# Phase B conv gate rebuilt from exp and reciprocal, with Pool setup reordered, the last normalisation moved to VectorE, and a deeper diagonal ring in phase C

A Trainium2 kernel in raw Bass, reviewed for correctness before it was run.

## The reference

~~~python
import jax, jax.numpy as jnp
from jax import lax
import numpy as np
D_MODEL = 1024
BATCH = 1
SEQ = 1024
DEPTH = 1
DEC_BATCH = 1
DEC_SEQ = 64
PAST_LEN = 128
CHUNK = 64
D_MIX = D_MODEL
D_ATTN = D_MIX // 2
D_CONV = D_MIX - D_ATTN
HEAD_DIM = 64
N_HEADS = D_ATTN // HEAD_DIM
CONV_WIDTH = 31
CONV_STATE = CONV_WIDTH - 1
Q_BLOCK = 128
PEER_HEADS = 8
PEER_NKEYS = 128
PEER_EXPERTS = PEER_NKEYS * PEER_NKEYS
PEER_QDIM = 256
PEER_HALF = PEER_QDIM // 2
PEER_TOPK = 16
PEER_TOK_BLOCK = 128
D_IN_PROJ = 3 * D_ATTN + N_HEADS + 2 * D_CONV
RMS_EPS = 1e-6
LN_EPS = 1e-5
kernel_name = 'hymba_conformer_fox_peer_stream_step'
def rms_norm(x, g):
    xf = x.astype(jnp.float32)
    y = xf * lax.rsqrt(jnp.mean(xf * xf, axis=-1, keepdims=True) + RMS_EPS)
    return (y * g.astype(jnp.float32)).astype(x.dtype)
def layer_norm(x, g, b):
    xf = x.astype(jnp.float32)
    mu = jnp.mean(xf, axis=-1, keepdims=True)
    xc = xf - mu
    var = jnp.mean(xc * xc, axis=-1, keepdims=True)
    y = xc * lax.rsqrt(var + LN_EPS) * g.astype(jnp.float32) + b.astype(jnp.float32)
    return y.astype(x.dtype)
def fox_attention(q, k, v, logf, k_past, v_past, logf_past):
    B, T, H, Dh = q.shape
    P = k_past.shape[1]
    L = P + T
    k_all = jnp.concatenate([k_past, k], axis=1).astype(jnp.float32)
    v_all = jnp.concatenate([v_past, v], axis=1).astype(jnp.float32)
    c_all = jnp.cumsum(jnp.concatenate([logf_past, logf], axis=1).astype(jnp.float32), axis=1)
    c_k = jnp.transpose(c_all, (0, 2, 1))
    key_pos = jnp.arange(L)
    qb = Q_BLOCK if T % Q_BLOCK == 0 else T
    nb = T // qb
    scale = HEAD_DIM ** -0.5
    q_blocks = jnp.transpose((q.astype(jnp.float32) * scale).reshape(B, nb, qb, H, Dh), (1, 0, 2, 3, 4))
    cq_blocks = jnp.transpose(c_all[:, P:].reshape(B, nb, qb, H), (1, 0, 3, 2))
    qpos_blocks = (P + jnp.arange(T)).reshape(nb, qb)
    def one_block(args):
        q_blk, cq, qpos = args
        s = jnp.einsum('bqhd,bkhd->bhqk', q_blk, k_all)
        s = s + cq[..., :, None] - c_k[:, :, None, :]
        s = jnp.where(key_pos[None, None, None, :] <= qpos[None, None, :, None], s, -jnp.inf)
        p = jax.nn.softmax(s, axis=-1)
        return jnp.einsum('bhqk,bkhd->bqhd', p, v_all)
    o = lax.map(one_block, (q_blocks, cq_blocks, qpos_blocks))
    return jnp.transpose(o, (1, 0, 2, 3, 4)).reshape(B, T, H * Dh).astype(q.dtype)
def conv_module(a, gate, conv_past, w_dw, b_dw, ln_g, ln_b):
    u = a * jax.nn.sigmoid(gate)
    u_full = jnp.concatenate([conv_past.astype(u.dtype), u], axis=1)
    y = lax.conv_general_dilated(u_full, w_dw[:, None, :].astype(u.dtype), window_strides=(1,),
                                 padding='VALID', dimension_numbers=('NWC', 'WIO', 'NWC'),
                                 feature_group_count=u.shape[-1])
    y = layer_norm(y + b_dw, ln_g, ln_b)
    return jax.nn.silu(y), u_full[:, -CONV_STATE:]
def peer_ffn(x, w_pq, sub_keys, u_emb, v_emb):
    B, T, D = x.shape
    n = B * T
    pad = (-n) % PEER_TOK_BLOCK
    xt = jnp.pad(x.reshape(n, D), ((0, pad), (0, 0)))
    nb = xt.shape[0] // PEER_TOK_BLOCK
    keys = sub_keys.astype(jnp.float32)
    def block(xb):
        t = xb.shape[0]
        q = (xb @ w_pq).astype(jnp.float32).reshape(t, PEER_HEADS, 2, PEER_HALF)
        s = jnp.einsum('thpd,phkd->thpk', q, keys)
        top_s, top_i = lax.top_k(s, PEER_TOPK)
        cand_s = (top_s[:, :, 0, :, None] + top_s[:, :, 1, None, :]).reshape(t, PEER_HEADS, PEER_TOPK * PEER_TOPK)
        cand_i = (top_i[:, :, 0, :, None] * PEER_NKEYS + top_i[:, :, 1, None, :]).reshape(t, PEER_HEADS, PEER_TOPK * PEER_TOPK)
        best_s, best_j = lax.top_k(cand_s, PEER_TOPK)
        expert = jnp.take_along_axis(cand_i, best_j, axis=-1)
        g = jax.nn.softmax(best_s, axis=-1)
        h = jnp.einsum('td,thkd->thk', xb, u_emb[expert])
        act = (g * jax.nn.gelu(h.astype(jnp.float32), approximate=False)).astype(xb.dtype)
        return jnp.einsum('thk,thkd->td', act, v_emb[expert])
    out = lax.map(block, xt.reshape(nb, PEER_TOK_BLOCK, D))
    return out.reshape(nb * PEER_TOK_BLOCK, D)[:n].reshape(B, T, D)
def hybrid_layer(x, k_past, v_past, logf_past, conv_past, g_mix, w_in, b_f, w_dw, b_dw, ln_g, ln_b,
                 w_out, g_ffn, w_pq, sub_keys, u_emb, v_emb):
    B, T, _ = x.shape
    h = rms_norm(x, g_mix)
    z = h @ w_in
    o1 = D_ATTN; o2 = 2 * D_ATTN; o3 = 3 * D_ATTN; o4 = o3 + N_HEADS; o5 = o4 + D_CONV
    q, k, v, f_logit, a, gate = jnp.split(z, [o1, o2, o3, o4, o5], axis=-1)
    q = q.reshape(B, T, N_HEADS, HEAD_DIM)
    k = k.reshape(B, T, N_HEADS, HEAD_DIM)
    v = v.reshape(B, T, N_HEADS, HEAD_DIM)
    logf = jax.nn.log_sigmoid((f_logit + b_f).astype(jnp.float32))
    attn = fox_attention(q, k, v, logf, k_past, v_past, logf_past)
    conv, conv_state = conv_module(a, gate, conv_past, w_dw, b_dw, ln_g, ln_b)
    x = x + jnp.concatenate([attn, conv], axis=-1) @ w_out
    x = x + peer_ffn(rms_norm(x, g_ffn), w_pq, sub_keys, u_emb, v_emb)
    return x, k, v, logf.astype(x.dtype), conv_state
def setup_inputs(seed: int = 0) -> dict:
    key = jax.random.key(seed)
    ks = jax.random.split(key, 24)
    f32 = jnp.float32
    nrm = lambda i, shape, s: jax.random.normal(ks[i], shape, f32) * s
    return {
        'x_prompt': nrm(0, (BATCH, SEQ, D_MODEL), 1.0),
        'x_sample': nrm(1, (DEC_BATCH, DEC_SEQ, D_MODEL), 1.0),
        'cache_k': nrm(2, (DEPTH, DEC_BATCH, PAST_LEN, N_HEADS, HEAD_DIM), 1.0),
        'cache_v': nrm(3, (DEPTH, DEC_BATCH, PAST_LEN, N_HEADS, HEAD_DIM), 1.0),
        'cache_logf': jax.nn.log_sigmoid(3.0 + nrm(4, (DEPTH, DEC_BATCH, PAST_LEN, N_HEADS), 0.5)),
        'state_conv': nrm(5, (DEPTH, DEC_BATCH, CONV_STATE, D_CONV), 0.5),
        'g_mix': 1.0 + nrm(6, (DEPTH, D_MODEL), 0.01),
        'w_in': nrm(7, (DEPTH, D_MODEL, D_IN_PROJ), D_MODEL ** -0.5),
        'b_f': 3.0 + nrm(8, (DEPTH, N_HEADS), 0.5),
        'w_dw': nrm(9, (DEPTH, CONV_WIDTH, D_CONV), CONV_WIDTH ** -0.5),
        'b_dw': nrm(10, (DEPTH, D_CONV), 0.01),
        'ln_g': 1.0 + nrm(11, (DEPTH, D_CONV), 0.01),
        'ln_b': nrm(12, (DEPTH, D_CONV), 0.01),
        'w_out': nrm(13, (DEPTH, D_MIX, D_MODEL), D_MIX ** -0.5),
        'g_ffn': 1.0 + nrm(14, (DEPTH, D_MODEL), 0.01),
        'w_pq': nrm(15, (DEPTH, D_MODEL, PEER_HEADS * PEER_QDIM), D_MODEL ** -0.5),
        'sub_keys': nrm(16, (DEPTH, 2, PEER_HEADS, PEER_NKEYS, PEER_HALF), PEER_HALF ** -0.5),
        'u_emb': nrm(17, (DEPTH, PEER_EXPERTS, D_MODEL), D_MODEL ** -0.5),
        'v_emb': nrm(18, (DEPTH, PEER_EXPERTS, D_MODEL), PEER_HEADS ** -0.5),
        'g_final': 1.0 + nrm(19, (D_MODEL,), 0.01),
    }
def reference(x_prompt, x_sample, cache_k, cache_v, cache_logf, state_conv, g_mix, w_in, b_f, w_dw, b_dw,
              ln_g, ln_b, w_out, g_ffn, w_pq, sub_keys, u_emb, v_emb, g_final):
    xp, xs = x_prompt, x_sample
    bp = xp.shape[0]
    kp_l, vp_l, fp_l, cp_l, ks_l, vs_l, fs_l, cs_l = [], [], [], [], [], [], [], []
    for l in range(DEPTH):
        w = (g_mix[l], w_in[l], b_f[l], w_dw[l], b_dw[l], ln_g[l], ln_b[l], w_out[l], g_ffn[l],
             w_pq[l], sub_keys[l], u_emb[l], v_emb[l])
        empty_kv = jnp.zeros((bp, 0, N_HEADS, HEAD_DIM), xp.dtype)
        empty_f = jnp.zeros((bp, 0, N_HEADS), jnp.float32)
        zero_conv = jnp.zeros((bp, CONV_STATE, D_CONV), xp.dtype)
        xp, kp, vp, fp, cp = hybrid_layer(xp, empty_kv, empty_kv, empty_f, zero_conv, *w)
        xs, ks_, vs_, fs_, cs_ = hybrid_layer(xs, cache_k[l], cache_v[l], cache_logf[l], state_conv[l], *w)
        kp_l.append(kp); vp_l.append(vp); fp_l.append(fp); cp_l.append(cp)
        ks_l.append(ks_); vs_l.append(vs_); fs_l.append(fs_); cs_l.append(cs_)
    y_prompt = rms_norm(xp, g_final)
    y_sample = rms_norm(xs, g_final)
    return (y_prompt, y_sample,
            jnp.stack(kp_l), jnp.stack(vp_l), jnp.stack(fp_l), jnp.stack(cp_l),
            jnp.stack(ks_l), jnp.stack(vs_l), jnp.stack(fs_l), jnp.stack(cs_l))
_drawn_inputs = setup_inputs
def setup_inputs(seed=0):
    import zlib
    import numpy as np
    out = dict(_drawn_inputs(seed))
    spreads = {}
    factors = {'cache_logf': 178.624,
     'g_mix': 4.077,
     'b_dw': 11.899,
     'ln_g': 25.58,
     'ln_b': 26.133,
     'g_ffn': 17.059,
     'g_final': 181.68,
     'cache_k': 3.908,
     'cache_v': 3.18}
    for name, (base, spread) in spreads.items():
        noise = np.random.default_rng([zlib.crc32(name.encode()), seed]).standard_normal(out[name].shape)
        drawn = base * np.exp(spread * noise) if base else spread * noise
        out[name] = __import__('jax').numpy.asarray(drawn.astype(out[name].dtype))
    for name, factor in factors.items():
        out[name] = (out[name] * factor).astype(out[name].dtype)
    return out
~~~

## The kernel before

This version passed the check below.

Parts that the change does not touch are left out, as marked.

~~~python
from contextlib import ExitStack
import numpy as np
import concourse.bass as bass
from concourse import mybir
F32 = mybir.dt.float32
U32 = mybir.dt.uint32
ALU = mybir.AluOpType
ACT = mybir.ActivationFunctionType
AX = mybir.AxisListType
P = 128
BANK = 512
MASKED = -1e30
RMS_EPS = 1e-6
LN_EPS = 1e-5
class Named:
    pass
class Chain:
    def __init__(self, eng, sem, base=0, held=None):
        self.eng, self.sem, self.base, self.n, self.held = eng, sem, base, 0, held
    def wait(self, sem, value):
        self.eng.wait_ge(sem, value)
        if self.held is not None:
            self.eng.sem_inc(self.held, 1)
    def link(self, ins):
        ins.then_inc(self.sem, 1)
        self.n += 1
        self.wait(self.sem, self.base + self.n)
    def at(self, base):
        self.base, self.n = base, 0
        return self
# ... lines 31 to 51 left out
def build(nc, x_prompt, x_sample, cache_k, cache_v, cache_logf, state_conv, g_mix, w_in, b_f, w_dw, b_dw,
# ... lines 53 to 62 left out
    d.x1 = nc.dram_tensor("x1_rows", (s.NB + 1, P, s.D), F32, kind="Internal").ap()
    d.xn2 = nc.dram_tensor("xn2_rows", (s.NB + 1, P, s.D), F32, kind="Internal").ap()
    with ExitStack() as ctx:
        g = Named()
        g.ident = ctx.enter_context(nc.sbuf_tensor("ident", [P, P], F32))
        g.neg_half = ctx.enter_context(nc.sbuf_tensor("neg_half", [P, 1], F32))
        g.ps = ctx.enter_context(nc.psum_tensor("ps", [P, 8, BANK], F32))
# ... lines 70 to 74 left out
def caches(nc, s, ctx):
    c = Named()
    def sb(name, shape):
        return ctx.enter_context(nc.sbuf_tensor(name, shape, F32))
# ... lines 79 to 87 left out
def phase_a(nc, s, d, g, c):
    with ExitStack() as ctx:
        def sb(name, shape):
            return ctx.enter_context(nc.sbuf_tensor(name, shape, F32))
        def sem(name):
            return ctx.enter_context(nc.semaphore(name))
        COLS = {}
# ... lines 95 to 98 left out
        ORDER = ("gate", "a", "f", "k", "q", "v")
        NPROJ = len(ORDER)
        HALO = s.TAPS - 1
# ... lines 102 to 127 left out
        NVEC = s.DCH + 3 * s.CCH
# ... lines 129 to 166 left out
        BLOCKS = s.NB + 1
        HB, GATE, A_, F_, Q_, K_, V_ = 0, 2, 3, 4, 5, 6, 7
        BANK_OF = {"gate": GATE, "a": A_, "f": F_, "q": Q_, "k": K_, "v": V_}
        KTB, UTB = 2, 0
        PAST = 1
        block = ctx.enter_context(nc.Block())
        @block.sync
        def _(sp):
            sp.dma_start(x[:, :], d.x_prompt[0, 0:P, :]).then_inc(x_here, 16)
            sp.dma_start(vecs[0:s.DCH, :], d.g_mix[0].rearrange("(c p) -> c p", p=P)).then_inc(small_here, 16)
            for i, v in enumerate((d.b_dw, d.ln_g, d.ln_b)):
                lo = s.DCH + i * s.CCH
# ... lines 179 to 181 left out
            sp.dma_start(bf[:, :], d.b_f[0].partition_broadcast(P)).then_inc(small_here, 16)
            sp.dma_start(k_aug[:, :, 0:s.HD], d.cache_k[0, 0]).then_inc(past_here, 16)
            sp.dma_start(logf_past[:, :], d.cache_logf[0, 0]).then_inc(past_here, 16)
            sp.dma_start(c.values[:, s.NB, :], d.cache_v[0, 0].rearrange("t h e -> t (h e)")).then_inc(past_here, 16)
# ... lines 186 to 189 left out
            def stores(b, kb, k_out, v_out, rows):
                sp.wait_ge(k_ready, b + 2)
                sp.dma_start(k_out, k_aug[0:rows, :, 0:s.HD]).then_inc(k_stored, 16)
                sp.wait_ge(v_ready, b + 2)
                sp.dma_start(v_out, c.values[0:rows, kb, :]).then_inc(v_stored, 16)
            def prompt_stores(b):
# ... lines 196 to 199 left out
                sp.wait_ge(k_ready, b + 2)
                sp.dma_start(k_rows[bass.ds(b * P, P)], k_aug[:, :, 0:s.HD]).then_inc(k_stored, 16)
                sp.wait_ge(v_ready, b + 2)
                sp.dma_start(v_rows[bass.ds(b * P, P), :], v).then_inc(v_stored, 16)
            sp.sem_inc(k_stored, 16)
            k_rows = d.k_prompt[0, 0]
            v_rows = d.v_prompt[0, 0].rearrange("t h e -> t (h e)")
            with sp.Fori(0, s.NB - 1) as b:
                sp.wait_ge(xn_ready, b + 1)
                sp.dma_start(x[:, :], d.x_prompt[0, bass.ds((b + 1) * P, P), :]).then_inc(x_here, 16)
                prompt_stores(b)
            sp.wait_ge(xn_ready, s.NB)
            sp.dma_start(x[0:s.TS, :], d.x_sample[0]).then_inc(x_here, 16)
            prompt_stores(s.NB - 1)
# ... lines 214 to 225 left out
        def _(pool):
            chain = Chain(pool, pool_chain, held=pool_held)
            chain.link(nc.gpsimd.memset(g.ident[:, :], 0.0))
            nc.gpsimd.affine_select(out=g.ident[:, :], in_=g.ident[:, :], compare_op=ALU.not_equal, fill=1.0,
                                    base=0, pattern=[[-1, P]], channel_multiplier=1).then_inc(consts, 1)
            nc.gpsimd.memset(g.neg_half[:, :], -0.5)
            chain.link(nc.gpsimd.memset(upto[:, :], 1.0))
            nc.gpsimd.affine_select(out=upto[:, :], in_=upto[:, :], compare_op=ALU.is_ge, fill=0.0,
                                    base=0, pattern=[[1, P]], channel_multiplier=-1).then_inc(consts, 1)
            chain.link(nc.gpsimd.memset(last_row[:, :], 0.0))
            nc.gpsimd.affine_select(out=last_row[:, :], in_=last_row[:, :], compare_op=ALU.not_equal, fill=1.0,
                                    base=1 - P, pattern=[[0, P]], channel_multiplier=1).then_inc(consts, 1)
            pool.wait_ge(past_here, 48)
            pool.wait_ge(cum_ready, 1)
            nc.gpsimd.tensor_scalar(k_aug[:, :, s.HD], cum_past[:, :], -1.0, None, ALU.mult).then_inc(kaug_ready, 1)
            SETUP_LINKS = chain.n
            LINKS = 3
# ... lines 243 to 256 left out
            def cum_columns(b, blk):
                chain.wait(cum_ready, PAST + b + 1)
                nc.gpsimd.tensor_copy(blk(c.cum), cum[:, :])
                chain.wait(kT_psum, PAST + b)
                nc.gpsimd.tensor_scalar(k_aug[:, :, s.HD], cum[:, :], -1.0, None, ALU.mult).then_inc(kaug_ready, 1)
            pool.sem_inc(logf_ready, 1)
            rms_scale(0)
# ... lines 264 to 274 left out
        def _(act):
# ... lines 276 to 288 left out
            def row_scale(b):
                act.wait_ge(x_here, 16 * (b + 1))
                chain.link(nc.scalar.activation(xn[:, :], x[:, :], ACT.Square, accum_out=ss[:, :]))
                nc.scalar.activation(ms[:, :], ss[:, :], ACT.Copy, bias=RMS_EPS, scale=1.0 / s.D).then_inc(ms_ready, 1)
            def normed(b):
                act.wait_ge(rstd_ready, b + 1)
                nc.scalar.mul(xn[:, :], x[:, :], rstd[:, 0:1]).then_inc(xn_ready, 1)
            def iteration(b, kb, q_dst, v_dst, prepare_next):
                act.wait_ge(setup_sb, 2)
# ... lines 298 to 304 left out
                act.wait_ge(u_ready, b + 1)
                nc.scalar.activation(sig[:, :], ps[:, GATE, :], ACT.Sigmoid).then_inc(sig_ready, 1)
                if prepare_next:
                    normed(b + 1)
                act.wait_ge(z_ready, b + 1)
                act.wait_ge(logf_ready, 2 * b + 1)
                chain.link(nc.scalar.activation(az[:, :], z[:, :], ACT.Abs))
                nc.scalar.activation(ez[:, :], az[:, :], ACT.Exp, scale=-1.0).then_inc(ez_ready, 1)
                act.wait_ge(ez_ready, b + 1)
                nc.scalar.activation(ln[:, :], ez[:, :], ACT.Ln, bias=1.0).then_inc(ln_ready, 1)
                act.wait_ge(proj_psum, NPROJ * b + 4)
                act.wait_ge(kT_psum, PAST + b)
                act.wait_ge(k_stored, 16 * b + 16)
                nc.scalar.copy(k_aug[:, :, 0:s.HD], ps[:, K_, :].rearrange("p (h e) -> p h e", e=s.HD)).then_inc(k_ready, 1)
                act.wait_ge(cum_psum, PAST + b + 1)
                act.wait_ge(kaug_ready, PAST + b)
                nc.scalar.copy(cum[:, :], ps[:, F_, s.H:2 * s.H]).then_inc(cum_ready, 1)
                act.wait_ge(proj_psum, NPROJ * b + 5)
                nc.scalar.mul(q_dst, ps[:, Q_, :], s.HD ** -0.5).then_inc(q_ready, 1)
                keys_out(PAST + b + 1, kb)
                act.wait_ge(proj_psum, NPROJ * b + 6)
# ... lines 326 to 331 left out
            SETUP_LINKS, LINKS = chain.n, 2
# ... lines 333 to 340 left out
        def _(pe):
            pe.wait_ge(consts, 3)
            pe.wait_ge(small_here, 16 * 7)
            for i in range(s.CCH):
# ... lines 345 to 356 left out
            def iteration(b, cum_before):
                pe.wait_ge(uT_ready, b + 1)
                pe.wait_ge(xn_ready, b + 1)
                for i in range(s.DCH):
                    ins = pe.transpose(ps[:, HB + i // 4, (i % 4) * P:(i % 4 + 1) * P], xn[:, i * P:(i + 1) * P], g.ident[:, :])
                    if i % 4 == 3:
                        ins.then_inc(hT_psum, 1)
                for name in ORDER:
# ... lines 365 to 376 left out
                    for i in range(s.DCH):
                        if name == "gate":
                            pe.wait_ge(hT_ready, s.DCH * b + i + 1)
                        if name == "v" and i == 0:
                            pe.wait_ge(logf_ready, 2 * b + 2)
# ... lines 382 to 398 left out
        def _(dve):
# ... lines 400 to 404 left out
            def iteration(b, y_of, rows, last):
                dve.wait_ge(proj_psum, NPROJ * b + 2)
                dve.wait_ge(sig_ready, b + 1)
                nc.vector.tensor_tensor(out=u[:, :], in0=ps[:, A_, :], in1=sig[:, :], op=ALU.mult).then_inc(u_ready, 1)
                dve.wait_ge(proj_psum, NPROJ * b + 3)
                nc.vector.tensor_tensor(out=z[:, :], in0=ps[:, F_, 0:s.H], in1=bf[:, :], op=ALU.add).then_inc(z_ready, 1)
                dve.wait_ge(uT_psum, b + 1)
                nc.vector.tensor_copy(uT[:, :, HALO:HALO + P], ps[:, UTB, :].rearrange("p (c t) -> p c t", t=P)).then_inc(uT_ready, 1)
                dve.wait_ge(uT_ready, b + 2)
                for j in range(s.TAPS):
                    for i in range(s.CCH):
# ... lines 416 to 418 left out
                        else:
                            dve.wait_ge(dve_chain, chain.base + chain.n - s.CCH + 1)
                            ins = nc.vector.scalar_tensor_tensor(out=dst, in0=src, scalar=tapsT[:, i, j:j + 1], in1=dst,
                                                                 op0=ALU.mult, op1=ALU.add)
                        ins.then_inc(dve_chain, 1)
                        chain.n += 1
                dve.wait_ge(dve_chain, chain.base + chain.n)
                if not last:
                    chain.link(nc.vector.tensor_copy(uT[:, :, 0:HALO], uT[:, :, P:P + HALO]))
            for free in (u_ready, uT_ready):
                dve.sem_inc(free, 1)
            SETUP_LINKS, LINKS = chain.n, s.TAPS * s.CCH + 1
# ... lines 431 to 438 left out
def phase_b(nc, s, d, g, c):
    with ExitStack() as ctx:
        def sb(name, shape):
            return ctx.enter_context(nc.sbuf_tensor(name, shape, F32))
        def sem(name):
            return ctx.enter_context(nc.semaphore(name))
        PAIR = 2
        HALF = BANK // P
        SPAN = PAIR * P
# ... lines 448 to 454 left out
        scores = sb("scores", [P, 2, s.T])
        probs = sb("probs", [P, 2, s.T])
        probsT = sb("probsT", [P, s.T])
        top = sb("row_max", [P, s.H])
        ntop = sb("neg_row_max", [P, s.H])
        rs = sb("row_sum", [P, s.H])
        rinv = sb("row_sum_inv", [P, s.H])
        stats = sb("ln_stats", [P, 6])
        mv = sb("ln_mv", [P, 2])
        var = sb("ln_var", [P, 1])
        lnr = sb("ln_rstd", [P, 1])
        z = sb("z_b", [P, s.DC])
        sig = sb("sig_b", [P, s.CCH, P])
        yn = sb("yn_b", [P, s.CCH, P])
        o = sb("o_b", [P, s.DA])
        catT = sb("catT", [P, s.DCH, P])
        xres = sb("xres_b", [P, s.D])
        x1 = sb("x1_b", [P, s.D])
        sq = sb("sq_b", [P, s.D])
        xn = sb("xn_b", [P, s.D])
        gf = sb("g_ffn_rows", [P, s.D])
        rms = sb("rms_b", [P, 3])
        w_here, x_here, gf_here = sem("w_here_b"), sem("x_here_b"), sem("gf_here")
        consts = sem("consts_b")
        q_staged, y_staged, c_staged = sem("q_staged"), sem("y_staged"), sem("c_staged")
        qT_psum, qT_ready = sem("qT_psum"), sem("qT_ready")
        s_psum, top_ready, p_ready = sem("s_psum"), sem("top_ready"), sem("p_ready")
        pT_psum, pTa_ready, pTd_ready, pv_psum = sem("pT_psum"), sem("pTa_ready"), sem("pTd_ready"), sem("pv_psum")
        y_psum, mv_ready, lnr_ready, z_ready = sem("y_psum"), sem("mv_ready"), sem("lnr_ready"), sem("z_ready_b")
        zT_psum, sig_ready, conv_ready = sem("zT_psum"), sem("sig_ready_b"), sem("conv_ready")
        o_ready, oT_psum, oT_ready = sem("o_ready"), sem("oT_psum"), sem("oT_ready")
        x1_psum, x1_ready, ss_ready, xn_ready = sem("x1_psum"), sem("x1_ready"), sem("ss_ready"), sem("xn_ready_b")
        x1_stored, xn_stored = sem("x1_stored"), sem("xn_stored")
        dve_chain, pool_chain, pool_held, dve_held = (sem(n + "_b") for n in ("dve_chain", "pool_chain", "pool_held", "dve_held"))
        ps = g.ps
        S_, PT_, O_, T_, X1_ = 0, 4, 6, 7, 2
        H = s.H
        BLOCKS = s.NB + 1
        def over_blocks(eng, body):
            for first in range(0, s.NB, PAIR):
                with eng.Fori(first, first + PAIR) as b:
                    body(b, nkb=first + PAIR, kb0=0, mask_at=lambda b: SPAN - P - (b - first) * P)
# ... lines 497 to 499 left out
        def _(sp):
            sp.dma_start(xres[:, :], d.x_prompt[0, 0:P, :]).then_inc(x_here, 16)
            sp.dma_start(gf[:, :], d.g_ffn[0].partition_broadcast(P)).then_inc(gf_here, 16)
            sp.dma_start(w_out[:, :, :], d.w_out[0].rearrange("(c p) n -> p c n", p=P)).then_inc(w_here, 16)
            x1_rows = d.x1.rearrange("b p n -> (b p) n")
            xn_rows = d.xn2.rearrange("b p n -> (b p) n")
            def store_x1(b):
                sp.dma_start(x1_rows[bass.ds(b * P, P), :], x1[:, :]).then_inc(x1_stored, 16)
            def store_xn(b):
                sp.wait_ge(xn_ready, b + 2)
                sp.dma_start(xn_rows[bass.ds(b * P, P), :], xn[:, :]).then_inc(xn_stored, 16)
            sp.sem_inc(x1_stored, 16)
            sp.sem_inc(xn_stored, 16)
            with sp.Fori(0, s.NB - 1) as b:
                sp.wait_ge(x1_ready, b + 2)
                sp.dma_start(xres[:, :], d.x_prompt[0, bass.ds((b + 1) * P, P), :]).then_inc(x_here, 16)
                store_x1(b)
                store_xn(b)
            sp.wait_ge(x1_ready, s.NB + 1)
            sp.dma_start(xres[0:s.TS, :], d.x_sample[0]).then_inc(x_here, 16)
            store_x1(s.NB - 1)
            store_xn(s.NB - 1)
            sp.wait_ge(x1_ready, s.NB + 2)
            store_x1(s.NB)
            store_xn(s.NB)
            sp.wait_ge(x1_stored, 16 * (BLOCKS + 1))
            sp.wait_ge(xn_stored, 16 * (BLOCKS + 1))
        @block.gpsimd
        def _(pool):
            chain = Chain(pool, pool_chain, held=pool_held)
            chain.link(nc.gpsimd.memset(mask[:, :], 0.0))
            nc.gpsimd.affine_select(out=mask[:, :], in_=mask[:, :], compare_op=ALU.is_ge, fill=MASKED,
                                    base=SPAN - P, pattern=[[-1, 2 * SPAN - P]], channel_multiplier=1).then_inc(consts, 1)
            nc.gpsimd.memset(q_aug[:, :, s.HD], 1.0)
            SETUP_LINKS, FIRST_LINKS, LINKS = chain.n, 3, 4
            def stage(b, queries, conv, cum):
                chain.wait(qT_psum, b + 1)
                nc.gpsimd.tensor_copy(q_aug[:, :, 0:s.HD], queries.rearrange("p (h e) -> p h e", e=s.HD)).then_inc(q_staged, 1)
                chain.wait(y_psum, b + 1)
                nc.gpsimd.tensor_copy(y_st[:, :, :], conv).then_inc(y_staged, 1)
                chain.wait(top_ready, H * b + 1)
                nc.gpsimd.tensor_copy(cb[:, :], cum).then_inc(c_staged, 1)
            def layer_norm_scale(b):
                chain.wait(mv_ready, b + 1)
                chain.link(nc.gpsimd.tensor_scalar(var[:, :], mv[:, 1:2], LN_EPS, None, ALU.add))
                nc.gpsimd.tensor_tensor(out=lnr[:, :], in0=var[:, :], in1=g.neg_half[:, :], op=ALU.pow).then_inc(lnr_ready, 1)
            def inverse_rms(b):
                chain.wait(ss_ready, b + 1)
                chain.link(nc.gpsimd.tensor_scalar(rms[:, 1:2], rms[:, 0:1], 1.0 / s.D, RMS_EPS, ALU.mult, ALU.add))
                chain.link(nc.gpsimd.tensor_tensor(out=rms[:, 2:3], in0=rms[:, 1:2], in1=g.neg_half[:, :], op=ALU.pow))
            def normed(b):
                chain.wait(xn_stored, 16 * (b + 1))
                chain.link(nc.gpsimd.tensor_scalar(xn[:, :], x1[:, :], rms[:, 2:3], None, ALU.mult))
                nc.gpsimd.tensor_tensor(out=xn[:, :], in0=xn[:, :], in1=gf[:, :], op=ALU.mult).then_inc(xn_ready, 1)
            def stage_next(b):
                stage(b + 1, c.queries[:, bass.ds(b + 1, 1), :].rearrange("p a n -> p (a n)"),
                      c.convT[:, :, bass.ds((b + 1) * P, P)],
                      c.cum[:, bass.ds(b + 1, 1), :].rearrange("p a n -> p (a n)"))
            pool.sem_inc(xn_ready, 1)
            stage(0, c.queries[:, 0, :], c.convT[:, :, 0:P], c.cum[:, 0, :])
            layer_norm_scale(0)
            stage_next(0)
            inverse_rms(0)
            assert chain.n == SETUP_LINKS + FIRST_LINKS
            pool.wait_ge(gf_here, 16)
            with pool.Fori(1, s.NB) as b:
                chain.at(SETUP_LINKS + FIRST_LINKS + (b - 1) * LINKS)
                layer_norm_scale(b)
                normed(b - 1)
                stage_next(b)
                inverse_rms(b)
                assert chain.n == LINKS
            chain.at(SETUP_LINKS + FIRST_LINKS + (s.NB - 1) * LINKS)
            layer_norm_scale(s.NB)
            normed(s.NB - 1)
            inverse_rms(s.NB)
            normed(s.NB)
        @block.tensor
        def _(pe):
            for free in (qT_psum, y_psum):
                pe.sem_inc(free, 1)
            def body(b, nkb, kb0, mask_at):
                def scores_of(h):
                    masked_from = nkb * P - SPAN
                    starts = list(range(0, masked_from, BANK)) + [masked_from]
                    for at, end in zip(starts, starts[1:] + [nkb * P]):
                        out = ps[:, S_ + 2 * (h % 2) + at // BANK, at % BANK:at % BANK + end - at]
                        ins = pe.matmul(out, qT[:, h, :], c.keysT[:, h, kb0 * P + at:kb0 * P + end],
                                        start=True, stop=at != masked_from)
                    pe.matmul(out, g.ident[:, :], mask[:, bass.ds(mask_at(b), SPAN)], start=False, stop=True).then_inc(s_psum, 1)
                def turn_probs(h):
                    pe.wait_ge(p_ready, 2 + H * b + h + 1)
# ... lines 592 to 595 left out
                def weigh_values(h):
# ... lines 597 to 602 left out
                    ins.then_inc(pv_psum, 1)
                def project(half, chunks):
                    for i in chunks:
                        ins = pe.matmul(ps[:, X1_ + half, :], catT[:, i, :], w_out[:, i, half * BANK:(half + 1) * BANK],
                                        start=(i == s.CCH), stop=(i == s.CCH - 1))
                    return ins
                pe.wait_ge(consts, 1)
                pe.wait_ge(qT_ready, b + 1)
                scores_of(0)
                pe.wait_ge(y_staged, b + 1)
                for i in range(s.CCH):
                    ins = pe.transpose(ps[:, T_, i * P:(i + 1) * P], y_st[:, i, :], g.ident[:, :])
                ins.then_inc(y_psum, 1)
                pe.wait_ge(x1_ready, b + 1)
                scores_of(1)
                for h in range(H):
                    turn_probs(h)
                    if h + 2 < H:
                        scores_of(h + 2)
                    if h + 2 == H:
                        pe.wait_ge(conv_ready, b + 2)
                        pe.wait_ge(w_here, 16)
                        pe.wait_ge(top_ready, 1 + H * (b + 1))
                        project(0, range(s.CCH, s.DCH))
                    weigh_values(h)
                    if h == 1:
                        pe.wait_ge(z_ready, b + 1)
                        for i in range(s.CCH):
                            ins = pe.transpose(ps[:, T_, i * P:(i + 1) * P], z[:, i * P:(i + 1) * P], g.ident[:, :])
                        ins.then_inc(zT_psum, 1)
                project(1, range(s.CCH, s.DCH - 2))
                pe.wait_ge(o_ready, b + 1)
# ... lines 635 to 651 left out
        def _(act):
            act.sem_inc(p_ready, 2)
            def body(b, nkb, kb0, mask_at):
                def exp(h):
                    act.wait_ge(top_ready, 1 + H * b + h + 1)
                    nc.scalar.activation(probs[:, h % 2, 0:nkb * P], scores[:, h % 2, 0:nkb * P], ACT.Exp,
                                         bias=ntop[:, h:h + 1], accum_out=rs[:, h:h + 1]).then_inc(p_ready, 1)
                exp(0)
                for h in range(H):
                    if h + 1 < H:
                        exp(h + 1)
                    act.wait_ge(pT_psum, H * b + h + 1)
                    width = min(nkb, 4) * P
                    nc.scalar.copy(probsT[:, 0:width], ps[:, PT_, 0:width]).then_inc(pTa_ready, 1)
                    if h == 2:
                        act.wait_ge(zT_psum, b + 1)
                        act.wait_ge(conv_ready, b + 1)
                        for i in range(s.CCH):
                            ins = nc.scalar.activation(sig[:, i, :], ps[:, T_, i * P:(i + 1) * P], ACT.Sigmoid,
                                                       bias=c.ln_b[:, i:i + 1], scale=c.ln_g[:, i:i + 1])
                        ins.then_inc(sig_ready, 1)
                act.wait_ge(oT_psum, b + 1)
                nc.scalar.copy(catT[:, 0:s.CCH, :], ps[:, T_, :].rearrange("p (c t) -> p c t", t=P)).then_inc(oT_ready, 1)
                if kb0 == 0:
                    queries_out(b + 1)
            def queries_out(b):
                act.wait_ge(qT_psum, b + 2)
                for i in range(2):
                    ins = nc.scalar.copy(qT[:, 4 * i:4 * i + 4, :], ps[0:s.HD + 1, PT_ + i, :].rearrange("p (h t) -> p h t", t=P))
                ins.then_inc(qT_ready, 1)
            queries_out(0)
            over_blocks(act, body)
        @block.vector
        def _(dve):
            chain = Chain(dve, dve_chain)
            for free in (conv_ready, x1_ready, top_ready):
                dve.sem_inc(free, 1)
            LINKS = H + 3
            def body(b, nkb, kb0, mask_at):
                chain.at(b * LINKS)
                def row_max(h):
                    dve.wait_ge(s_psum, H * b + h + 1)
                    dve.wait_ge(p_ready, H * b + h + 1)
                    banks = ps[:, S_ + 2 * (h % 2):S_ + 2 * (h % 2) + 2, :].rearrange("p a n -> p (a n)")
                    chain.link(nc.vector.tensor_scalar(scores[:, h % 2, 0:nkb * P], banks[:, 0:nkb * P], cb[:, h:h + 1], None,
                                                       ALU.add, ALU.max, accum_out=top[:, h:h + 1]))
                    nc.vector.tensor_scalar(ntop[:, h:h + 1], top[:, h:h + 1], -1.0, None, ALU.mult).then_inc(top_ready, 1)
                dve.wait_ge(c_staged, b + 1)
                row_max(0)
                row_max(1)
                dve.wait_ge(y_psum, b + 2)
                chain.link(nc.vector.bn_stats(stats[:, :], ps[:, T_, :]))
                dve.sem_inc(dve_held, 1)
                nc.vector.bn_aggr(mv[:, :], stats[:, :]).then_inc(mv_ready, 1)
                dve.wait_ge(mv_ready, b + 1)
                dve.wait_ge(lnr_ready, b + 1)
                nc.vector.tensor_scalar(z[:, :], ps[:, T_, :], mv[:, 0:1], lnr[:, 0:1], ALU.subtract, ALU.mult).then_inc(z_ready, 1)
                for h in range(H):
                    if nkb > HALF:
                        dve.wait_ge(pT_psum, H * b + h + 1)
                        nc.vector.tensor_copy(probsT[:, BANK:nkb * P], ps[:, PT_ + 1, 0:nkb * P - BANK]).then_inc(pTd_ready, 1)
                    if h + 2 < H:
                        row_max(h + 2)
                    if h == 2:
                        dve.wait_ge(sig_ready, b + 1)
                        for i in range(s.CCH):
                            ins = nc.vector.tensor_scalar(yn[:, i, :], ps[:, T_, i * P:(i + 1) * P], c.ln_g[:, i:i + 1],
                                                          c.ln_b[:, i:i + 1], ALU.mult, ALU.add)
                        chain.link(ins)
                        nc.vector.tensor_tensor(out=catT[:, s.CCH:s.DCH, :], in0=yn[:, :, :], in1=sig[:, :, :],
                                                op=ALU.mult).then_inc(conv_ready, 1)
                dve.wait_ge(pv_psum, H * (b + 1))
                chain.link(nc.vector.reciprocal(rinv[:, :], rs[:, :]))
                nc.vector.tensor_tensor(out=o[:, :].rearrange("p (h e) -> p h e", e=s.HD),
                                        in0=ps[:, O_, :].rearrange("p (h e) -> p h e", e=s.HD),
                                        in1=rinv[:, :].unsqueeze(2).broadcast_to([P, H, s.HD]), op=ALU.mult).then_inc(o_ready, 1)
                dve.wait_ge(x1_psum, b + 1)
                dve.wait_ge(x_here, 16 * (b + 1))
                dve.wait_ge(x1_stored, 16 * (b + 1))
                dve.wait_ge(xn_ready, b + 1)
                nc.vector.tensor_tensor(out=x1[:, :], in0=ps[:, X1_:X1_ + 2, :].rearrange("p a n -> p (a n)"), in1=xres[:, :],
                                        op=ALU.add).then_inc(x1_ready, 1)
                dve.wait_ge(x1_ready, b + 2)
                nc.vector.tensor_tensor_reduce(out=sq[:, :], in0=x1[:, :], in1=x1[:, :], scale=1.0, scalar=0.0, op0=ALU.mult,
                                               op1=ALU.add, accum_out=rms[:, 0:1]).then_inc(ss_ready, 1)
                assert chain.n == LINKS
            over_blocks(dve, body)
def phase_c(nc, s, d, g):
    with ExitStack() as ctx:
        def sb(name, shape, dt=F32):
            return ctx.enter_context(nc.sbuf_tensor(name, shape, dt))
        def sem(name):
            return ctx.enter_context(nc.semaphore(name))
        K, PH = s.K, s.PH
        RING = 8
        DIAGS = 4
        AHEAD = 6
        PAIR = 2 * s.HALF
        NEG = -3.0e38
        w_pq = sb("w_pq_sb", [P, s.DCH, PH * PAIR])
        keysT = sb("sub_keysT", [P, 2, PH, s.NKEYS])
        xn_next = sb("xn_next", [P, s.D])
        xn_after = sb("xn_after", [P, s.D])
        xn = sb("xn_c", [P, s.D])
        xnT = sb("xnT_c", [P, s.DCH, P])
        u_rows = sb("u_rows", [P, RING, s.D])
        v_rows = sb("v_rows", [P, RING, s.D])
        keys = v_rows[:, 0:2, :].rearrange("p a n -> p (a n)").rearrange("p (x e) -> p x e", e=s.HALF)
# ... lines 760 to 808 left out
        ACC_, Q_, QT_, S_, XT_ = 0, 2, 3, 4, 5
        KEY_BANKS = (ACC_, ACC_ + 1, QT_, S_)
        USES = K // RING
        U_FREE, V_FREE = RING, RING + K
        FIRST = 2
        CATCH_UP = [[2, 3], [4, 5], [6], [7, 8], [9], [10, 11], [12], [13]]
        STRIDE = {1: 3, 2: 2}
        SAMPLE_CHOSEN = lambda v: s.NB * PH + PH // 2 + 2 * (v + 1)
# ... lines 817 to 822 left out
        def _(sp):
# ... lines 824 to 836 left out
            for h in range(PH):
                sp.dma_start(w_pq[:, :, h * PAIR:(h + 1) * PAIR],
                             d.w_pq[0][:, h * PAIR:(h + 1) * PAIR].rearrange("(c p) n -> p c n", p=P)).then_inc(w_here[h], 16)
            sp.dma_start(gf[:, :], d.g_final.partition_broadcast(P)).then_inc(gf_here, 16)
            sp.sem_inc(y_stored, 16)
            load_rows(1, d.xn2[1])
# ... lines 843 to 850 left out
        @block.gpsimd
        def _(pool):
            def wait(semaphore, value):
                pool.wait_ge(semaphore, value)
                pool.sem_inc(pool_held, 1)
            nc.gpsimd.memset(zeros[:, :], 0.0).then_inc(consts, 1)
            nc.gpsimd.tensor_tensor(out=ident_twice[:, :], in0=g.ident[:, 0:s.TS], in1=g.ident[:, s.TS:P],
                                    op=ALU.add).then_inc(consts, 1)
            nc.gpsimd.iota(count[:, :], pattern=[[1, K]], base=0, channel_multiplier=0,
                           allow_small_or_imprecise_dtypes=True).then_inc(consts, 1)
            def gather(table, ring, here, used, free, n, h, k):
                wait(used, free - RING + K * n + k + 1)
# ... lines 863 to 868 left out
            def gather_v(n, h, k):
                gather(d.v_emb[0], v_rows, v_here, v_used, V_FREE, n, h, k)
            pool.wait_ge(experts_ready, 1)
            for k in range(K):
                gather_u(0, 0, k)
# ... lines 874 to 878 left out
            def inverse_rms(b, rows):
                pool.wait_ge(ms_ready, b + 1)
                nc.gpsimd.tensor_tensor(out=rms[0:rows, 2:3], in0=rms[0:rows, 1:2], in1=g.neg_half[0:rows, :],
                                        op=ALU.pow).then_inc(rstd_ready, 1)
# ... lines 883 to 906 left out
        def _(pe):
# ... lines 908 to 960 left out
            for r in range(FIRST + 2):
# ... lines 962 to 965 left out
                score(r, r)
            pe.wait_ge(consts, 3)
            pe.wait_ge(out_ready, 1)
            sums(P, True)
# ... lines 970 to 991 left out
        def _(act):
# ... lines 993 to 1009 left out
            def gate_exps(r, slot, parity):
                act.wait_ge(best_ready, r + 1)
                nc.scalar.activation(exps[:, bass.ds(slot, 1), :].rearrange("p a k -> p (a k)"), best[:, parity, :], ACT.Exp,
                                     bias=nbest[:, parity:parity + 1], accum_out=expsum[:, bass.ds(slot, 1)]).then_inc(exps_ready, 1)
            def gelus(n, parity):
                act.wait_ge(u_used, U_FREE + K * (n + 1))
                act.wait_ge(act_ready, n + 1)
                nc.scalar.activation(gelu[:, parity, :], dots[:, parity, :], ACT.Gelu).then_inc(gelu_ready, 1)
            def diagonals(n, parity, ks, rows):
                for k in ks:
                    act.wait_ge(act_ready, n + 2)
                    act.wait_ge(v_used, V_FREE + K * n + k - DIAGS + 1)
                    source = g.ident if rows == P else ident_twice
                    nc.scalar.mul(diag[:, k % DIAGS, 0:rows], source[:, 0:rows], act_w[:, parity, k:k + 1]).then_inc(diag_ready, 1)
            def close(b, rows):
                act.wait_ge(sum_psum, b + 1)
# ... lines 1026 to 1068 left out
            with act.Fori(1, s.NB) as i:
# ... lines 1070 to 1082 left out
                close(i, P)
            act.wait_ge(consts, 3)
            for v in range(PH // 2):
                n = s.NB * PH + v
# ... lines 1087 to 1093 left out
        def _(dve):
# ... lines 1095 to 1098 left out
            def choose(r, parity, slot, refill=True):
# ... lines 1100 to 1117 left out
                nc.vector.tensor_tensor(out=cand[:, :, :], in0=top[:, 0, :].unsqueeze(2).broadcast_to([P, K, K]),
                                        in1=top[:, 1, :].unsqueeze(1).broadcast_to([P, K, K]), op=ALU.add).then_inc(dve_chain, 1)
                chain.n += 1
                dve.wait_ge(dve_chain, chain.base + chain.n)
                chain.link(nc.vector.tensor_copy(top_f[:, :, :], top_i[:, :, :]))
                dve.wait_ge(exps_ready, r + 1)
# ... lines 1124 to 1130 left out
                settle(nc.vector.max_index(best_j[:, 8:K], best_[:, 8:K], flat_left))
                nc.vector.tensor_scalar(nbest_, best_[:, 0:1], -1.0, None, ALU.mult).then_inc(best_ready, 1)
                nc.vector.tensor_scalar(ij[:, 0, :], best_j[:, :], 4, None, ALU.logical_shift_right)
                chain.link(nc.vector.tensor_scalar(ij[:, 1, :], best_j[:, :], K - 1, None, ALU.bitwise_and))
# ... lines 1135 to 1142 left out
                nc.vector.scalar_tensor_tensor(out=experts[:, bass.ds(slot, 1), :].rearrange("p a k -> p (a k)"), in0=key_f[:, 0, :],
                                               scalar=float(s.NKEYS), in1=key_f[:, 1, :], op0=ALU.mult,
                                               op1=ALU.add).then_inc(experts_ready, 1)
            def dot(n, parity):
                for k in range(K):
# ... lines 1148 to 1163 left out
            ALL, LOWER, UPPER = slice(0, P), slice(0, s.TS), slice(s.TS, P)
# ... lines 1165 to 1194 left out
            CHOOSE = 13
# ... lines 1196 to 1243 left out
INPUTS = ["x_prompt", "x_sample", "cache_k", "cache_v", "cache_logf", "state_conv", "g_mix", "w_in", "b_f", "w_dw",
          "b_dw", "ln_g", "ln_b", "w_out", "g_ffn", "w_pq", "sub_keys", "u_emb", "v_emb", "g_final"]
def kernel(**inputs):
# ... lines 1247 to 1250 left out
    for name in INPUTS:
        a = np.ascontiguousarray(inputs[name])
        arrays["in_" + name] = a
        args.append(nc.dram_tensor("in_" + name, a.shape, mybir.dt.from_np(a.dtype), kind="ExternalInput").ap())
# ... lines 1255 to 1260 left out
    for i, shape in enumerate(outs):
        args.append(nc.dram_tensor(f"out_{i}", shape, F32, kind="ExternalOutput").ap())
# ... lines 1263 to 1266 left out
~~~

## The change

The conv branch's SiLU no longer uses the Sigmoid activation. VectorE clamps the normalised value at -87, ScalarE takes exp(-y) with the function it already runs for the softmax, and VectorE adds one, inverts in two halves and multiplies, spread over heads 2 to 5. Pool stages the first queries before it builds the mask, and VectorE does the last block's RMS scaling in one fused instruction. TensorE takes the conv half of the output projection one head later, and phase C gets eight diagonal slots instead of four.

~~~diff
--- before.py
+++ after.py
@@ -9,8 +9,9 @@
 AX = mybir.AxisListType
 P = 128
 BANK = 512
 MASKED = -1e30
+LEAST = -87.0
 RMS_EPS = 1e-6
 LN_EPS = 1e-5
 class Named:
     pass
@@ -463,9 +464,10 @@
         mv = sb("ln_mv", [P, 2])
         var = sb("ln_var", [P, 1])
         lnr = sb("ln_rstd", [P, 1])
         z = sb("z_b", [P, s.DC])
-        sig = sb("sig_b", [P, s.CCH, P])
+        ew = sb("ew_b", [P, s.CCH, P])
+        held_yn = sb("held_yn", [P, s.CCH, P])
         yn = sb("yn_b", [P, s.CCH, P])
         o = sb("o_b", [P, s.DA])
         catT = sb("catT", [P, s.DCH, P])
         xres = sb("xres_b", [P, s.D])
@@ -480,9 +482,10 @@
         qT_psum, qT_ready = sem("qT_psum"), sem("qT_ready")
         s_psum, top_ready, p_ready = sem("s_psum"), sem("top_ready"), sem("p_ready")
         pT_psum, pTa_ready, pTd_ready, pv_psum = sem("pT_psum"), sem("pTa_ready"), sem("pTd_ready"), sem("pv_psum")
         y_psum, mv_ready, lnr_ready, z_ready = sem("y_psum"), sem("mv_ready"), sem("lnr_ready"), sem("z_ready_b")
-        zT_psum, sig_ready, conv_ready = sem("zT_psum"), sem("sig_ready_b"), sem("conv_ready")
+        zT_psum, ew_ready, conv_ready = sem("zT_psum"), sem("ew_ready"), sem("conv_ready")
+        yn_ready, last_rms_ready = sem("yn_ready"), sem("last_rms_ready")
         o_ready, oT_psum, oT_ready = sem("o_ready"), sem("oT_psum"), sem("oT_ready")
         x1_psum, x1_ready, ss_ready, xn_ready = sem("x1_psum"), sem("x1_ready"), sem("ss_ready"), sem("xn_ready_b")
         x1_stored, xn_stored = sem("x1_stored"), sem("xn_stored")
         dve_chain, pool_chain, pool_held, dve_held = (sem(n + "_b") for n in ("dve_chain", "pool_chain", "pool_held", "dve_held"))
@@ -526,16 +529,13 @@
             sp.wait_ge(xn_stored, 16 * (BLOCKS + 1))
         @block.gpsimd
         def _(pool):
             chain = Chain(pool, pool_chain, held=pool_held)
-            chain.link(nc.gpsimd.memset(mask[:, :], 0.0))
-            nc.gpsimd.affine_select(out=mask[:, :], in_=mask[:, :], compare_op=ALU.is_ge, fill=MASKED,
-                                    base=SPAN - P, pattern=[[-1, 2 * SPAN - P]], channel_multiplier=1).then_inc(consts, 1)
-            nc.gpsimd.memset(q_aug[:, :, s.HD], 1.0)
-            SETUP_LINKS, FIRST_LINKS, LINKS = chain.n, 3, 4
-            def stage(b, queries, conv, cum):
+            FIRST_LINKS, LINKS = 4, 4
+            def stage_queries(b, queries):
                 chain.wait(qT_psum, b + 1)
                 nc.gpsimd.tensor_copy(q_aug[:, :, 0:s.HD], queries.rearrange("p (h e) -> p h e", e=s.HD)).then_inc(q_staged, 1)
+            def stage_others(b, conv, cum):
                 chain.wait(y_psum, b + 1)
                 nc.gpsimd.tensor_copy(y_st[:, :, :], conv).then_inc(y_staged, 1)
                 chain.wait(top_ready, H * b + 1)
                 nc.gpsimd.tensor_copy(cb[:, :], cum).then_inc(c_staged, 1)
@@ -551,30 +551,35 @@
                 chain.wait(xn_stored, 16 * (b + 1))
                 chain.link(nc.gpsimd.tensor_scalar(xn[:, :], x1[:, :], rms[:, 2:3], None, ALU.mult))
                 nc.gpsimd.tensor_tensor(out=xn[:, :], in0=xn[:, :], in1=gf[:, :], op=ALU.mult).then_inc(xn_ready, 1)
             def stage_next(b):
-                stage(b + 1, c.queries[:, bass.ds(b + 1, 1), :].rearrange("p a n -> p (a n)"),
-                      c.convT[:, :, bass.ds((b + 1) * P, P)],
-                      c.cum[:, bass.ds(b + 1, 1), :].rearrange("p a n -> p (a n)"))
+                stage_queries(b + 1, c.queries[:, bass.ds(b + 1, 1), :].rearrange("p a n -> p (a n)"))
+                stage_others(b + 1, c.convT[:, :, bass.ds((b + 1) * P, P)],
+                             c.cum[:, bass.ds(b + 1, 1), :].rearrange("p a n -> p (a n)"))
             pool.sem_inc(xn_ready, 1)
-            stage(0, c.queries[:, 0, :], c.convT[:, :, 0:P], c.cum[:, 0, :])
+            nc.gpsimd.memset(q_aug[:, :, s.HD], 1.0)
+            stage_queries(0, c.queries[:, 0, :])
+            chain.link(nc.gpsimd.memset(mask[:, :], 0.0))
+            nc.gpsimd.affine_select(out=mask[:, :], in_=mask[:, :], compare_op=ALU.is_ge, fill=MASKED,
+                                    base=SPAN - P, pattern=[[-1, 2 * SPAN - P]], channel_multiplier=1).then_inc(consts, 1)
+            stage_others(0, c.convT[:, :, 0:P], c.cum[:, 0, :])
             layer_norm_scale(0)
             stage_next(0)
             inverse_rms(0)
-            assert chain.n == SETUP_LINKS + FIRST_LINKS
+            assert chain.n == FIRST_LINKS, chain.n
             pool.wait_ge(gf_here, 16)
             with pool.Fori(1, s.NB) as b:
-                chain.at(SETUP_LINKS + FIRST_LINKS + (b - 1) * LINKS)
+                chain.at(FIRST_LINKS + (b - 1) * LINKS)
                 layer_norm_scale(b)
                 normed(b - 1)
                 stage_next(b)
                 inverse_rms(b)
                 assert chain.n == LINKS
-            chain.at(SETUP_LINKS + FIRST_LINKS + (s.NB - 1) * LINKS)
+            chain.at(FIRST_LINKS + (s.NB - 1) * LINKS)
             layer_norm_scale(s.NB)
             normed(s.NB - 1)
             inverse_rms(s.NB)
-            normed(s.NB)
+            pool.sem_inc(last_rms_ready, 1)
         @block.tensor
         def _(pe):
             for free in (qT_psum, y_psum):
                 pe.sem_inc(free, 1)
@@ -618,9 +623,9 @@
                 for h in range(H):
                     turn_probs(h)
                     if h + 2 < H:
                         scores_of(h + 2)
-                    if h + 2 == H:
+                    if h + 1 == H:
                         pe.wait_ge(conv_ready, b + 2)
                         pe.wait_ge(w_here, 16)
                         pe.wait_ge(top_ready, 1 + H * (b + 1))
                         project(0, range(s.CCH, s.DCH))
@@ -662,15 +667,12 @@
                         exp(h + 1)
                     act.wait_ge(pT_psum, H * b + h + 1)
                     width = min(nkb, 4) * P
                     nc.scalar.copy(probsT[:, 0:width], ps[:, PT_, 0:width]).then_inc(pTa_ready, 1)
-                    if h == 2:
-                        act.wait_ge(zT_psum, b + 1)
+                    if h == 3:
+                        act.wait_ge(yn_ready, b + 1)
                         act.wait_ge(conv_ready, b + 1)
-                        for i in range(s.CCH):
-                            ins = nc.scalar.activation(sig[:, i, :], ps[:, T_, i * P:(i + 1) * P], ACT.Sigmoid,
-                                                       bias=c.ln_b[:, i:i + 1], scale=c.ln_g[:, i:i + 1])
-                        ins.then_inc(sig_ready, 1)
+                        nc.scalar.activation(ew[:, :, :], held_yn[:, :, :], ACT.Exp, scale=-1.0).then_inc(ew_ready, 1)
                 act.wait_ge(oT_psum, b + 1)
                 nc.scalar.copy(catT[:, 0:s.CCH, :], ps[:, T_, :].rearrange("p (c t) -> p c t", t=P)).then_inc(oT_ready, 1)
                 if kb0 == 0:
                     queries_out(b + 1)
@@ -685,9 +687,9 @@
         def _(dve):
             chain = Chain(dve, dve_chain)
             for free in (conv_ready, x1_ready, top_ready):
                 dve.sem_inc(free, 1)
-            LINKS = H + 3
+            LINKS = H + 6
             def body(b, nkb, kb0, mask_at):
                 chain.at(b * LINKS)
                 def row_max(h):
                     dve.wait_ge(s_psum, H * b + h + 1)
@@ -712,14 +714,22 @@
                         nc.vector.tensor_copy(probsT[:, BANK:nkb * P], ps[:, PT_ + 1, 0:nkb * P - BANK]).then_inc(pTd_ready, 1)
                     if h + 2 < H:
                         row_max(h + 2)
                     if h == 2:
-                        dve.wait_ge(sig_ready, b + 1)
+                        dve.wait_ge(zT_psum, b + 1)
                         for i in range(s.CCH):
                             ins = nc.vector.tensor_scalar(yn[:, i, :], ps[:, T_, i * P:(i + 1) * P], c.ln_g[:, i:i + 1],
                                                           c.ln_b[:, i:i + 1], ALU.mult, ALU.add)
                         chain.link(ins)
-                        nc.vector.tensor_tensor(out=catT[:, s.CCH:s.DCH, :], in0=yn[:, :, :], in1=sig[:, :, :],
+                        nc.vector.tensor_scalar(held_yn[:, :, :], yn[:, :, :], LEAST, None, ALU.max).then_inc(yn_ready, 1)
+                    if h == 4:
+                        dve.wait_ge(ew_ready, b + 1)
+                        chain.link(nc.vector.tensor_scalar(ew[:, :, :], ew[:, :, :], 1.0, None, ALU.add))
+                    if h in (4, 5):
+                        half = slice((h - 4) * s.CCH // 2, (h - 3) * s.CCH // 2)
+                        chain.link(nc.vector.reciprocal(ew[:, half, :], ew[:, half, :]))
+                    if h == 5:
+                        nc.vector.tensor_tensor(out=catT[:, s.CCH:s.DCH, :], in0=yn[:, :, :], in1=ew[:, :, :],
                                                 op=ALU.mult).then_inc(conv_ready, 1)
                 dve.wait_ge(pv_psum, H * (b + 1))
                 chain.link(nc.vector.reciprocal(rinv[:, :], rs[:, :]))
                 nc.vector.tensor_tensor(out=o[:, :].rearrange("p (h e) -> p h e", e=s.HD),
@@ -735,17 +745,22 @@
                 nc.vector.tensor_tensor_reduce(out=sq[:, :], in0=x1[:, :], in1=x1[:, :], scale=1.0, scalar=0.0, op0=ALU.mult,
                                                op1=ALU.add, accum_out=rms[:, 0:1]).then_inc(ss_ready, 1)
                 assert chain.n == LINKS
             over_blocks(dve, body)
+            dve.wait_ge(last_rms_ready, 1)
+            dve.wait_ge(gf_here, 16)
+            dve.wait_ge(xn_stored, 16 * (s.NB + 1))
+            nc.vector.scalar_tensor_tensor(out=xn[:, :], in0=x1[:, :], scalar=rms[:, 2:3], in1=gf[:, :],
+                                           op0=ALU.mult, op1=ALU.mult).then_inc(xn_ready, 1)
 def phase_c(nc, s, d, g):
     with ExitStack() as ctx:
         def sb(name, shape, dt=F32):
             return ctx.enter_context(nc.sbuf_tensor(name, shape, dt))
         def sem(name):
             return ctx.enter_context(nc.semaphore(name))
         K, PH = s.K, s.PH
         RING = 8
-        DIAGS = 4
+        DIAGS = 8
         AHEAD = 6
         PAIR = 2 * s.HALF
         NEG = -3.0e38
         w_pq = sb("w_pq_sb", [P, s.DCH, PH * PAIR])
~~~

## The check

The check is the build for the chip, then a run in the instruction-level simulator with its race detector on. The run must end, and the outputs must be finite and agree with the reference within bounds. The ways it can end:

A. it passes
B. a data race: two accesses to the same memory (SBUF, PSUM or DRAM) that nothing orders, a PSUM bank conflict among them
C. a semaphore race: a wait that different increments can meet, or an increment or clear that is not ordered with a wait and can change what the wait sees
D. deadlock or hang: instructions wait on each other for ever, whether the build finds the cycle, the simulator stops, or the run times out
E. NaN or inf turns up in an output or on the way
F. wrong values: finite, but they differ from the reference by more than the check allows
G. a read of memory that was never written or still holds another tile's data, or an access out of bounds
H. the build refuses the kernel: no space, an operand or instruction that the hardware rules do not allow, or a check of the builder such as low-precision accumulation
I. the chip stops the program with an error

## The review, before the run

**VectorE chain.** The trip now has eight `row_max` links, `bn_stats`, the last `yn`, the add, two reciprocals and `rinv`. That is 14, and `LINKS = H + 6` is 14. `chain.at(b * LINKS)` and the closing assertion agree for every `nkb`.

**Pool chain.** The mask memset, `layer_norm_scale(0)` and two links of `inverse_rms(0)` give `FIRST_LINKS` = 4. A loop trip has 1 + 1 + 2 = 4. The bases `FIRST_LINKS + (b - 1) * LINKS` follow on without a gap.

**Bank T_ (7).** TensorE writes the z transposes and increments `zT_psum`; VectorE now waits `zT_psum, b + 1` itself. ScalarE no longer reads the bank at this point. TensorE overwrites it only after `o_ready, b + 1`, which VectorE raises after the linked `yn` reads. Safe.

**`yn`, `held_yn`, `ew`.**
- `held_yn` is rewritten only after VectorE met `ew_ready` of the block before, so ScalarE has read it.
- `ew` is written by ScalarE after `act.wait_ge(conv_ready, b + 1)`, which is the previous block's product.
- `yn`'s last reader raises `conv_ready`. TensorE waits for it before the projection, and VectorE then waits `x1_psum`, so the next write is ordered.
- Each in-place step on `ew` is linked before the next one. With CCH = 4 the halves are 0:2 and 2:4.

**Deadlock.** ScalarE at h = 3 has issued exp(4) and copied `probsT` before it waits `yn_ready`. VectorE raises that at h = 2, which needs `row_max(4)` (exp(2) done) and the z transposes from TensorE's h = 1. VectorE at h = 4 waits `ew_ready`, which needs nothing later than that. `conv_ready` comes at h = 5, after `row_max(7)`, and TensorE asks for it at h = 7. No cycle.

**Banks 2 and 3.** The X1 banks are also the odd heads' score banks. `project(0, ...)` still waits `top_ready, 1 + H * (b + 1)`, so `row_max(7)` has been read out. No scores are issued at h = 7. The accumulation has bank 2 to itself.

**Pool setup.** The memset of `q_aug`'s ones column is directly followed by the wait and the copy that raises `q_staged`. The mask memset is linked before `affine_select`, so it has finished before `affine_select` reads `mask`. TensorE still waits `consts, 1`.

**Last normalisation.**
- `rms[:, 2:3]` is complete at `last_rms_ready`, because the pow is linked first.
- `gf` has its own wait.
- `xn` is free at `xn_stored` ≥ 16·(NB+1): the initial 16 plus NB stores.
- `xn_ready` reaches NB+2 as one initial, NB from Pool and one from VectorE. The last cannot overtake the others, since `xn_stored` depends on SP having seen NB+1.

**Numerics.** exp(87) is about 6.1e37, finite. Its reciprocal, 1.6e-38, is still a normal float. Large positive y gives exp → 0 and a gate of 1. With `ln_g` near 25, |y| above 87 does occur, so the clamp is needed, and it is there. The product then is about 1e-36 against zero in the reference.

**Phase C ring.** Slot `k % DIAGS` with K = 16 stays consistent across n, since 8 divides 16. The wait `V_FREE + K * n + k - DIAGS + 1` is exactly "use of k − 8 finished", matching `gather_v`'s own credit rule.

**Space.** Phase B plus the caches comes to about 190 KiB per partition by my sizes. `held_yn` adds 2 KiB, below the roughly 208 KiB usable. Phase C adds 2 KiB to roughly 180. Two more semaphores are harmless.

**Least trust.** The phase C ring deserves it. The diagonal declaration, TensorE's use of the slots and parts of ScalarE's loop are not shown. If some other ScalarE write was ordered only through the tighter `v_used` wait, it would now race. The visible code gives no sign of that: `gelus`, `gate_exps` and `close` have their own waits.

A 86%, B 5%, C 2%, D 2%, E 1%, F 1%, G 1%, H 2%, I 0%.

Forecast: A

## The result

The version passed the check.

## Why

No run of an altered version is shown beyond the pass itself, so every slip below is reasoned from the code and marked "not run".

**The gate's hand-offs.** VectorE used to wait `sig_ready`, which ScalarE raised after its own wait on `zT_psum`. With Sigmoid gone, VectorE reads bank `T_` first and carries the wait itself: `dve.wait_ge(zT_psum, b + 1)`. Without that line the order would hang on waits made for other data, such as the `s_psum` wait of `row_max(4)`, whose scores TensorE issues after the transposes of `z` (not run).

After that, `yn_ready` orders `held_yn` from VectorE to ScalarE, and `ew_ready` orders `ew` back. In the next block, `act.wait_ge(conv_ready, b + 1)` keeps ScalarE off `ew` until the previous product has read it. `held_yn` needs no further wait, because VectorE met `ew_ready` in the block before.

**In-place steps on `ew`.** The add and both reciprocals go through `chain.link`, so each has finished before VectorE continues. With CCH = 4 the halves are 0:2 and 2:4, which cover all four chunks. A product placed at h = 4 would have used the second half before it was inverted (not run).

**Chain counts.** VectorE makes 8 + 1 + 1 + 1 + 2 + 1 = 14 links a trip, and `LINKS = H + 6` is 14. Pool's setup has four links, and each loop trip has four. Leaving VectorE's `LINKS` at H + 3 would have failed `assert chain.n == LINKS` while the kernel was being built (not run).

**No cycle.** ScalarE's h = 3 step waits for `yn_ready`, which VectorE raises in its earlier h = 2 step. That step needs exp(2), already issued by ScalarE, and TensorE's work up to the scores of head 4, which it issues at its h = 2, after the transposes of h = 1. VectorE's h = 4 step waits for `ew_ready`, which needs no later VectorE work. `conv_ready` comes at h = 5, before TensorE asks for it at h = 7.

The move of TensorE's wait from h = 6 to h = 7 looks like a choice of timing. What VectorE's h = 5 step needs of TensorE, the turned probabilities of head 5 and the scores of head 7, is issued before that point, so the old place shows no cycle either (not run).

**Projection banks.** `project(0, ...)` writes bank 2, one of the odd heads' score banks. The last scores, for head 7, are issued at h = 5. `pe.wait_ge(top_ready, 1 + H * (b + 1))` says that all eight row maxima have been taken.

**Last block.** `rms[:, 2:3]` is safe because the `pow` is linked before `pool.sem_inc(last_rms_ready, 1)`. An unlinked `pow` could have let the increment go out before its data (not run). `xn` is free at `16 * (s.NB + 1)`, that is the initial 16 plus NB stores. `xn_ready` totals 1 + NB + 1, which meets the last store's NB + 2.

**Numerics.** `ln_g` is near 25.6, so a normalised value below about -3.5 takes y past -88.7, where exp(-y) leaves fp32. `LEAST = -87.0` holds exp at about 6.1e37 and its reciprocal at about 1.6e-38, still a normal number. Without the clamp, exp of such a value would be expected to overflow on the way (not run).

**Diagonal ring.** With `DIAGS` equal to `RING`, the two waits on `v_used` ask for the same value: 24 - 8 + 16n + k + 1. Eight divides K = 16, so a slot keeps its meaning from one n to the next.

**Not settled.** The declaration of `diag`, TensorE's use of its slots and the increments of `v_used` are in lines left out. For these, and for the space totals, only the pass speaks. The gain in speed is not shown either.

## On a chip

The pass does not show how close the chip's own exp table keeps the gate near an input of 87; the Trainium skill's "ScalarE: Activation LUTs" gives exp a 400-ULP budget and measures errors up to 165 ULP in [1,2). Nothing shown covers the speed of the new order or a chip run of this version.

## The review in hindsight

The forecast was right. What decided it was following each buffer through a full cycle, including the return edge: `held_yn` through the previous `ew_ready`, `ew` through the previous `conv_ready`, and `xn` through `xn_stored`. The link counts of 14 and 4 and the `xn_ready` total of NB + 2 were worked out with numbers, which closed the places where moved work most easily loses a count.

The clamp was checked at both ends, the exponential and its reciprocal, against the actual size of `ln_g`.

The space figures of about 190 and 180 KiB rest partly on declarations that are left out. What can be counted is the growth in phase B: `sig` goes, `ew` and `held_yn` come, so 2 KiB net. The review rightly named the phase C ring as the place of least trust, since its consumer cannot be seen.

## What to carry to other kernels

When a step moves from one engine to another, list every wait that the old engine made on behalf of its followers, and check that the new reader makes each of them itself or is ordered by another wait that implies it. Count chain links again for every trip and for the setup, and follow each new buffer round to its next write. When a fused function is rebuilt from exp and reciprocal, work out both extremes with the real input scales. When a ring is made deeper, check that its depth divides the period of the index and that the credit wait moves with it.
